# A change to a kernel

A Trainium2 kernel in raw Bass. Each change is traced through the code before it is run; then its result is given, and at the end why.

## The inputs

From the reference program:

~~~python
D_MODEL = 1024
BATCH = 1
SEQ = 4096
DEPTH = 1
N_MIXERS = 2
GRID_W = 64
N_FOURIER_GROUPS = 4
FOURIER_GROUP_DIM = D_MODEL // N_FOURIER_GROUPS
N_HEADS = 16
HEAD_DIM = D_MODEL // N_HEADS
WIN_ROWS = 8
WIN_COLS = 16
N_EXPERTS = 32
N_GROUPS = 4
EXPERTS_PER_GROUP = N_EXPERTS // N_GROUPS
TOP_K = 2
D_EXPERT = D_MODEL // 2
ROUTE_BLOCK = 256
DEEPNORM_ALPHA = (2 * DEPTH) ** 0.25
DEEPNORM_BETA = (8 * DEPTH) ** -0.25
LN_EPS = 1e-5
N_FOURIER_LAYERS = (DEPTH + N_MIXERS - 1) // N_MIXERS
N_NA_LAYERS = DEPTH // N_MIXERS
kernel_name = 'hybrid_fnet_natten_grouped_moe_deepnorm'
_drawn_inputs = setup_inputs
def setup_inputs(seed: int = 0) -> dict:
    key = jax.random.key(seed)
    ks = jax.random.split(key, 14)
    f32 = jnp.float32
    def nrm(k, shape, scale):
        return jax.random.normal(k, shape, f32) * scale
    d_inv = D_MODEL ** -0.5
    return {
        'x': nrm(ks[0], (BATCH, SEQ, D_MODEL), 1.0),
        'fourier_w_in': nrm(ks[1], (N_FOURIER_LAYERS, D_MODEL, D_MODEL), d_inv),
        'fourier_w_out': nrm(ks[2], (N_FOURIER_LAYERS, D_MODEL, D_MODEL), d_inv * DEEPNORM_BETA),
        'na_w_qkv': nrm(ks[3], (N_NA_LAYERS, D_MODEL, 3 * D_MODEL), d_inv),
        'na_rpb': nrm(ks[4], (N_NA_LAYERS, N_HEADS, 2 * WIN_ROWS - 1, 2 * WIN_COLS - 1), 0.02),
        'na_w_out': nrm(ks[5], (N_NA_LAYERS, D_MODEL, D_MODEL), d_inv * DEEPNORM_BETA),
        'router_w': nrm(ks[6], (D_MODEL, N_EXPERTS), d_inv),
        'router_b': nrm(ks[7], (N_EXPERTS,), 0.01),
        'expert_w_gate': nrm(ks[8], (DEPTH, N_EXPERTS, D_MODEL, D_EXPERT), d_inv),
        'expert_w_up': nrm(ks[9], (DEPTH, N_EXPERTS, D_MODEL, D_EXPERT), d_inv),
        'expert_w_down': nrm(ks[10], (DEPTH, N_EXPERTS, D_EXPERT, D_MODEL), D_EXPERT ** -0.5 * DEEPNORM_BETA),
        'ln_g': 1.0 + nrm(ks[11], (DEPTH, 2, D_MODEL), 0.02),
        'ln_b': nrm(ks[12], (DEPTH, 2, D_MODEL), 0.02),
    }
def setup_inputs(seed=0):
    import zlib
    import numpy as np
    out = dict(_drawn_inputs(seed))
    spreads = {}
    factors = {}
    for name, (base, spread) in spreads.items():
        noise = np.random.default_rng([zlib.crc32(name.encode()), seed]).standard_normal(out[name].shape)
        drawn = base * np.exp(spread * noise) if base else spread * noise
        out[name] = __import__('jax').numpy.asarray(drawn.astype(out[name].dtype))
    for name, factor in factors.items():
        out[name] = (out[name] * factor).astype(out[name].dtype)
    return out
~~~

## The kernel

This version passes the check below. Parts that the changes do not touch are left out, as marked.

~~~python
from contextlib import ExitStack
import numpy as np
import concourse.bass as bass
from concourse import mybir
P = 128
S, D = 4096, 1024
N2 = S // P
GROUP_DIM = 256
NG = D // GROUP_DIM
CH = D // P
HALF = 512
E, EG, EPG = 32, 4, 8
F = 512
FC = F // P
PAIRS = P // 2
GROUPS = PAIRS // 4
TILES = S // P
LANES = P // 2
UNIT, MIDDLE, NARROW = 320, 288, 256
LISTS = E + EG
CAP = 35 * P
FILL = 512
STARTS = -(-S // UNIT)
MAX_UNITS = 2 * S // UNIT + E
SLOTS = 6
PIECES, GU_PIECES = 12, 8
# ... lines 27 to 35 left out
I32 = mybir.dt.int32
# ... lines 37 to 39 left out
ds = bass.ds
# ... lines 41 to 78 left out
    before = (np.arange(P)[:, None] < np.arange(P)[None, :]) * 1.0
# ... lines 80 to 88 left out
    at, cols, off = {}, [], 0
# ... lines 90 to 96 left out
def own_wait(eng, sem, value, gate):
    eng.wait_ge(sem, value)
    eng.sem_inc(gate, 1)
PASSES = ((0, 0), (0, 1), (1, 0))
class Steps:
    def __init__(self, eng, sem):
        self.eng, self.sem, self.start, self.k = eng, sem, 0, 0
    def begin(self, start):
        self.start, self.k = start, 0
    def link(self, ins):
        self.k += 1
        ins.then_inc(self.sem, 1)
        self.eng.wait_ge(self.sem, self.start + self.k)
# ... lines 110 to 113 left out
def is_first(g, n=1):
    return isinstance(g, int) and g < n
def s2_base(g):
    if isinstance(g, int):
        return 0 if g == 0 else 4 if g == 1 else 8 * (g - 1)
    return 8 * g - 8
def tr_base(g):
    if isinstance(g, int) and g >= GROUPS - 1:
        return 8 * g if g == GROUPS - 1 else 8 * (GROUPS - 1) + 4
    return 8 * g + 4
# ... lines 124 to 127 left out
def rep_last(v, n):
    return bass.AP(v.tensor, v.offset, [list(d) for d in v.ap] + [[0, n]])
def trunk_kernel(nc, x, w_in, w_out, router_w, router_b, w_gate, w_up, w_down, ln_g, ln_b,
# ... lines 131 to 133 left out
    lists = nc.dram_tensor("token_lists", [LISTS * CAP + P, 2], I32).ap()
    acc = nc.dram_tensor("sums", [S + FILL + P, D], F32).ap()
    with ExitStack() as ctx:
        def at(name, kib, cols, dt=F32):
# ... lines 138 to 142 left out
            def take(self, name, cols, dt=F32):
                self.byte, lo = self.byte + (cols * 4 + 31) // 32 * 32, self.byte
                assert self.byte <= self.end, name
                return at(name, lo / 1024, cols, dt)
        def sem(name):
            return ctx.enter_context(nc.semaphore(name))
        A = [at("a_hi", 0, CH * D, F32R), at("a_lo", 32, CH * D, F32R)]
        B = [at("b_hi", 64, CH * D, F32R), at("b_lo", 96, CH * D, F32R)]
        A, B = ([v.rearrange("p (c n) -> p c n", c=CH) for v in w] for w in (A, B))
# ... lines 152 to 164 left out
        edge = [at("edge_hi", 176, D, F32R), at("edge_lo", 180, D, F32R)]
        edge = [v.rearrange("p (c n) -> p c n", c=CH) for v in edge]
# ... lines 167 to 173 left out
        grow = Row(192, 200)
# ... lines 175 to 194 left out
        keep = Row(200, 207.8)
        cst = keep.take("cst", consts.shape[1])
# ... lines 197 to 204 stand in the diff
        eps_c, eps2_c = eps[:, 0:1], eps[:, 1:2]
        rb = keep.take("rb", E)
        mid = keep.take("mid", CH * NG)
        lent3 = keep.take("lent3", 6, I32)
        lent_in_t, lent, pad_d = (lent3[:, 2 * i:2 * i + 2] for i in range(3))
# ... lines 210 to 220 left out
            return v
# ... lines 222 to 227 stand in the diff
        onehot = [small("onehot0", 2, E), small("onehot1", 2, E)]
        top = [small("top0", 2, EG), small("top1", 2, EG)]
        kmax, gsum, geq = (small(n, 2, EG) for n in ("kmax", "gsum", "geq"))
        gmax, gden = small("gmax", 2), small("gden", 2)
        gk, destf = small("gk", 2, 2), small("destf", 2, 3)
# ... lines 233 to 235 left out
        f1, ident, before, ones = (cview(n) for n in ("f1", "ident", "before", "ones"))
        first, firstg, ebase, ustep = (cview(n) for n in ("first", "firstg", "ebase", "ustep"))
        unit_c, expert_c = cview("unit"), cview("expert")
        zer = bass.AP(before.tensor, before.offset, [list(before.ap[0]), [0, LANES]])
# ... lines 240 to 246 stand in the diff
        rwv = rw.rearrange("p (c e) -> p c e", c=CH)
        w_in_s = w_in_t.rearrange("p (c n) -> p c n", c=CH)
# ... lines 249 to 258 left out
        xt = [v.rearrange("p (m c n) -> p m c n", m=2, c=CH) for v in xt_t]
        rows = rows_t.rearrange("p (b s d) -> p b s d", b=2, s=2)
        hT = hT_t.rearrange("p (c s n) -> p c s n", c=CH, s=2)
        xrow_s = [v.rearrange("p (d c) -> p c d", c=CH) for v in xrow]
        pairs = [ctx.enter_context(nc.psum_tensor(f"ps{i}", [P, D], F32)) for i in range(4)]
        bank = [pairs[i // 2][:, (i % 2) * HALF:(i % 2 + 1) * HALF] for i in range(8)]
# ... lines 265 to 270 stand in the diff
        psLtab = bank[4][0:1, 0:2 * P]
# ... lines 272 to 281 left out
        xj_ps, xj_ev = sem("xj_ps"), sem("xj_ev")
# ... lines 283 to 293 stand in the diff
        tab_ok = sem("tab_ok")
        utab_made, utab_ps = sem("utab_made"), sem("utab_ps")
        ab_ps, ab_hi, ab_lo, xl_ev = sem("ab_ps"), sem("ab_hi"), sem("ab_lo"), sem("xl_ev")
# ... lines 297 to 303 stand in the diff
        silu_ok, hid_ok, hh_ev, hl_ev, hch_ev, hcl_ev = (
            sem(n) for n in ("silu_ok", "hid_ok", "hh_ev", "hl_ev", "hch_ev", "hcl_ev"))
# ... lines 306 to 312 stand in the diff
        lents_in, batch_ok = sem("lents_in"), sem("batch_ok")
# ... lines 314 to 339 left out
        def ab_dst(j, part):
            return (B, A)[j // B_JOBS][part][:, j % B_JOBS // 2, j % 2 * HALF:(j % 2 + 1) * HALF]
        def s2_bank(jj):
# ... lines 343 to 348 stand in the diff
            return xt[part][:, m, 2 * jj:2 * jj + 2, :].rearrange("p c (q n) -> p c q n", q=2)
# ... lines 350 to 379 left out
        def _(sp):
# ... lines 381 to 443 left out
            def load_entries(row):
                sp.dma_start(ent_in[:, 0:2, :], lists[ds(row, NARROW), :].rearrange("(k p) w -> p k w", p=P)
                             ).then_inc(entries_in, 16)
# ... lines 447 to 453 stand in the diff
                return sp.value_load(ltab[:, ds(u, 1)], min_val=0, max_val=MAX_LN)
            def load_piece(u, e, j):
                if not is_first(u) or j >= SLOTS:
                    sp.wait_ge(wlo_ok, PIECES * u + j - SLOTS + 1)
# ... lines 458 to 468 stand in the diff
            own_wait(sp, ent_ok, 1, sp_gate)
# ... lines 470 to 478 stand in the diff
                    load_piece(u, e, j)
                    if j == 0:
                        tile = ln_slot(u)
                        own_wait(sp, lent_ok, u, sp_gate)
# ... lines 483 to 499 left out
        def _(pe):
# ... lines 501 to 584 left out
            def second_stage(g, i, b):
                base_j = s2_base(g)
                pe.wait_ge(yt_in[b], 32 * i + 32)
                for jj in range(4):
                    if jj < 2 and not is_first(g, 3):
                        pe.wait_ge(xj_ev, base_j - 1 + jj)
                    elif jj == 3:
                        pe.wait_ge(xj_ev, base_j + 1)
                        pe.wait_ge(xl_ev, 4 * g + 1)
                    for c in range(2):
                        for q in range(2):
                            lo = c * 256 + q * P
                            cc = 2 * jj + c
                            mm = nc.tensor.matmul(s2_bank(jj)[:, lo:lo + P],
# ... lines 599 to 620 stand in the diff
                    for s in range(2):
# ... lines 622 to 658 stand in the diff
                nc.tensor.matmul(r2, ones, msum[:, 0], start=True, stop=False)
                nc.tensor.matmul(r2, ones, msum[:, 1], start=False, stop=True).then_inc(rk_ps, 1)
            def group(g, i, b):
                pe.wait_ge(xj_ev, s2_base(g) + 4)
                pe.wait_ge(xl_ev, 4 * g + 4)
                if is_first(g):
                    pe.wait_ge(edge_ok, 2)
                product(g, 1, psQ, B, q_ev, q_ps, edge_row=is_first(g))
                if not is_first(g, 2):
                    turn_scores(g - 2)
                product(g, 0, psP, A, p_ev, p_ps)
                if not (isinstance(g, int) and g == GROUPS - 1):
                    second_stage(g + 1, i if b == 0 else i + 1, 1 - b)
                if not is_first(g, 2):
                    ranks(g - 2)
                if not is_first(g):
                    turn_rows(g - 1, 1 - b, tr_base(g))
                    router(g - 1, tr_base(g))
            second_stage(0, 0, 0)
            group(0, 0, 0)
            group(1, 0, 1)
# ... lines 680 to 693 stand in the diff
                                      start=True, stop=True)
            mm.then_inc(utab_ps, 1)
            pe.wait_ge(lcol_made, 1)
            for k in range(2):
                mm = nc.tensor.matmul(psLtab[:, k * P:(k + 1) * P], lcol[:, k:k + 1], ident,
# ... lines 699 to 706 left out
            def turn_x(k):
                for c in range(2 * k, 2 * k + 2):
                    for t in range(2):
                        lo = (c % 2) * NARROW + t * P
                        mm = nc.tensor.transpose(psT[k % 2][:, lo:lo + P], xrow_s[t][:, c, :], ident)
                mm.then_inc(x_ps, 1)
            def turn_xc():
# ... lines 714 to 716 left out
                mm.then_inc(xc_ps, 1)
            def gate_or_up(ps, w, k, n):
                for i, (l, r) in enumerate(PASSES):
                    for c in range(CH):
                        mm = nc.tensor.matmul(ps[k % 2][:, 0:n], w[l][:, c, k * P:(k + 1) * P],
                                              mxT[r][:, c, 0:n], start=(i == c == 0),
# ... lines 723 to 728 stand in the diff
                        pe.wait_ge(silu_ok, 4 * u + k - 1)
                    gate_or_up(psG, wg, k, n).then_inc(g_ps, 1)
                pe.wait_ge(wlo_ok, PIECES * u + GU_PIECES)
# ... lines 732 to 744 left out
            def down_c(u, h):
                cols = slice(h * HALF, (h + 1) * HALF)
                for r in range(2):
                    for c in range(FC):
                        mm = nc.tensor.matmul(psY[h], hidC[:, c, :], wd[r][:, c, cols],
                                              start=(r == c == 0), stop=(r == 1 and c == FC - 1))
# ... lines 751 to 760 stand in the diff
# ... lines 761 to 794 left out
                with pe.If(wide > 0):
# ... lines 796 to 800 left out
# ... lines 801 to 818 stand in the diff
        def _(act):
            def empty(dst, src, j):
                act.wait_ge(job_ps, j + 1)
                nc.scalar.copy(dst, src).then_inc(job_act, 1)
# ... lines 823 to 836 left out
            def empty_s2(g):
                for jj in range(4):
# ... lines 839 to 841 left out
                    a.then_inc(xj_ev, 1)
            def empty_turn(base_j, g):
                for jj in range(4):
                    act.wait_ge(xj_ps, base_j + jj + 1)
# ... lines 846 to 858 stand in the diff
                if not is_first(g):
                    empty_turn(tr_base(g), g - 1)
                    scores(g - 1)
                act.wait_ge(var_ok, g + 1)
                nc.scalar.activation(lnstd[:, 0:2], lnmv[:, 0:2, 1], ACT.Sqrt, bias=eps_c).then_inc(std_ok, 1)
# ... lines 864 to 877 left out
            def split(u, j):
                act.wait_ge(wraw_in[j % SLOTS], 16 * (PIECES // SLOTS * u + j // SLOTS + 1))
                nc.scalar.copy(piece(0, j), wraw[:, j % SLOTS, :]).then_inc(whi_ok, 1)
            def turn_x(u, k):
                act.wait_ge(x_ps, 4 * u + k + 1)
                nc.scalar.copy(mxT[0][:, 2 * k:2 * k + 2, 0:NARROW],
                               psT[k % 2].rearrange("p (c n) -> p c n", c=2)).then_inc(xh_ev, 1)
# ... lines 885 to 906 left out
            def unit(u, more):
# ... lines 908 to 937 left out
                with act.If(wide > 0):
                    y_cross(u, 0)
# ... lines 940 to 956 stand in the diff
# ... lines 957 to 962 left out
        def _(dve):
            step = Steps(dve, dve_step)
            link = step.link
# ... lines 966 to 972 stand in the diff
# ... lines 973 to 1006 left out
            def empty_s2(g):
                for jj in range(4):
# ... lines 1009 to 1012 left out
                    a.then_inc(xl_ev, 1)
            def statistics(src, s):
                nc.vector.bn_stats(lnst[:, s, 0, :], src[:, 0:HALF])
# ... lines 1016 to 1028 stand in the diff
                    a = nc.vector.tensor_tensor(rows[:, b, s, :], rows[:, b, s, :], psP[:, :], ALU.add)
                a.then_inc(p_ev, 1)
                dve.wait_ge(p_ev, g + 1)
                for s in range(2):
                    a = statistics(rows[:, b, s, :], s)
                a.then_inc(var_ok, 1)
            def rows_finish(g, b):
                dve.wait_ge(var_ok, g + 1)
                for s in range(2):
                    nc.vector.scalar_tensor_tensor(rows[:, b, s, :], rows[:, b, s, :], lnmv[:, s, 0:1], lng[:, :],
                                                   ALU.subtract, ALU.mult).then_inc(hg_ok, 1)
                dve.wait_ge(std_ok, g + 1)
                link(nc.vector.reciprocal(lnrs[:, 0:2], lnstd[:, 0:2]))
                for s in range(2):
                    dve.wait_ge(hg_ok, 2 * g + s + 1)
                    nc.vector.scalar_tensor_tensor(rows[:, b, s, :], rows[:, b, s, :], lnrs[:, s:s + 1], lnb[:, :],
                                                   ALU.mult, ALU.add).then_inc(h_ok, 1)
            def grp(v):
# ... lines 1047 to 1055 stand in the diff
                    link(nc.vector.tensor_reduce(top[k], grp(cur), AX, ALU.max))
                    link(nc.vector.tensor_tensor(grp(eq), grp(cur), rep_last(top[k], EPG), ALU.is_equal))
# ... lines 1058 to 1073 left out
                for k in range(2):
# ... lines 1075 to 1099 stand in the diff
                    link(nc.vector.tensor_reduce(
# ... lines 1101 to 1109 stand in the diff
                if not is_first(g, 2):
                    step.begin(2 * ROWS_STEPS + (ROUTE_STEPS + ROWS_STEPS) * (g - 2))
                    choose(g - 2)
                if not (isinstance(g, int) and g == GROUPS - 1):
# ... lines 1114 to 1123 stand in the diff
            dve.wait_ge(edge_read, 1)
            dve.wait_ge(edge_zero, 2)
            dve.wait_ge(xl_ev, 4)
            nc.vector.tensor_copy(edge[1][:, :, 0], xt[1][:, 1, :, 0].bitcast(F32)).then_inc(edge_read, 1)
            dve.wait_ge(edge_read, 2)
            nc.vector.tensor_copy(xt[1][:, 1, :, 0], zer[:, 0:CH]).then_inc(edge_ok, 1)
            dve.wait_ge(rb_in, 32)
            dve.wait_ge(ln_in, 32)
            group(0, 0, 0)
            group(1, 1, 0)
# ... lines 1134 to 1151 stand in the diff
            link(nc.vector.tensor_scalar_max(upick, upick, 1.0))
# ... lines 1153 to 1181 left out
            def turn_x(u, k):
                dve.wait_ge(xh_ev, 4 * u + k + 1)
                nc.vector.tensor_tensor(mxT[1][:, 2 * k:2 * k + 2, 0:NARROW],
                                        psT[k % 2].rearrange("p (c n) -> p c n", c=2),
                                        mxT[0][:, 2 * k:2 * k + 2, 0:NARROW].bitcast(F32),
                                        ALU.subtract).then_inc(xlo_ev, 1)
# ... lines 1188 to 1266 left out
            def unit(u, more):
# ... lines 1268 to 1304 left out
                with dve.If(wide > 0):
                    y_c(u, 0)
# ... lines 1307 to 1318 stand in the diff
            dve.wait_ge(ln2_in, 32)
# ... lines 1320 to 1345 left out
        def _(pool):
# ... lines 1347 to 1354 left out
            def fetch(g, i, b):
# ... lines 1356 to 1358 left out
                nc.gpsimd.tensor_copy(rowg[:, 2 * b:2 * b + 2], rowix[:, ds(2 * g, 2)]
                                      ).then_inc(rowg_ok, 1)
                own_wait(pool, rowg_ok, g + 1, pool_gate)
                for s in range(2):
                    pool.indirect_dma_start(
# ... lines 1364 to 1376 stand in the diff
                own_wait(pool, dest_ok, g + 1, pool_gate)
                for k in range(3):
# ... lines 1379 to 1386 stand in the diff
                    for dst in (hd, acc):
                        pool.indirect_dma_start(
                            dst, bass.IndirectOffsetOnAxis(ap=rowg[:, 2 * b + s:2 * b + s + 1], axis=0),
                            rows[:, b, s, :], None).then_inc(h_out[b], 16)
            def group(g, b, i):
# ... lines 1392 to 1403 stand in the diff
            pool.wait_ge(pad_out, 80)
# ... lines 1405 to 1408 left out
            with pool.Fori(1, GROUPS // 2 - 1) as i:
                for b in range(2):
# ... lines 1411 to 1425 stand in the diff
                    ).then_inc(xrow_in, 16)
# ... lines 1427 to 1432 stand in the diff
            def gathered(u):
# ... lines 1434 to 1439 stand in the diff
                                        yrow[t], None, compute_op=ALU.add).then_inc(done, 16)
            def turned(u):
                pool.wait_ge(x_ps, 4 * u + 4)
                own_wait(pool, xc_ps, u + 1, pool_gate)
            def ln_gather(u):
                if not is_first(u):
                    own_wait(pool, lrow_out, 16 * u, pool_gate)
                own_wait(pool, lent_in, 16 * u + 16, pool_gate)
                nc.gpsimd.tensor_copy(lent, lent_in_t).then_inc(lent_ok, 1)
                own_wait(pool, lent_ok, u + 1, pool_gate)
                pool.indirect_dma_start(lnrow, None, acc, bass.IndirectOffsetOnAxis(ap=lent[:, 0:1], axis=0)
                                        ).then_inc(lrow_in, 16)
# ... lines 1452 to 1455 left out
            def unit(u, ahead):
# ... lines 1457 to 1470 left out
                if ahead:
                    nc.gpsimd.tensor_copy(ent_now, ent_next).then_inc(entc_ok, 1)
                    own_wait(pool, entc_ok, u + 2, pool_gate)
                    ln_store(u + 1)
                if ahead == 2:
                    gathered(u + 2)
# ... lines 1477 to 1482 stand in the diff
            gathered(0)
            nc.gpsimd.tensor_copy(ent_now, ent_in).then_inc(ent_ok, 1)
            own_wait(pool, ent_ok, 1, entc_ok)
# ... lines 1486 to 1488 left out
            gather_c(1)
# ... lines 1490 to 1496 stand in the diff
            second_last = before_last(pool)
# ... lines 1498 to 1501 left out
            own_wait(pool, lrow_out, 16 * second_last + 32, pool_gate)
# ... lines 1503 to 1538 left out
~~~

## The check

Each version is built for the chip and then run in the instruction-level simulator with its race detector on. The run must end, and the outputs must be finite and agree with the reference within bounds. A version can fail by a data race, a semaphore race, a deadlock, NaN or inf, wrong values, a read of memory that it has not written, or a refusal by the build. The simulator fills memory that was never written with NaN and refuses most reads of bytes that still belong to an earlier tile. The race detector takes semaphore waits and drains, with what follows from them, as order. Queue order serves between TensorE's matmuls and transposes, except in the row-tile case below; on another engine it does not order a compute instruction's write after an earlier compute instruction's read, whatever the distance. It also counts as data races, when nothing orders them, two engines on one PSUM bank and 32-partition quadrant, reads included; two matmuls from different row tiles of one tiling mode into one bank and quadrant; and two Pool instructions in which different Q7 cores both read or both write the same 16 partitions, the cores being counted from each operand's start partition. A wait on an engine's compute instruction covers its earlier compute instructions. Most reads of SBUF or PSUM bytes last written under another tensor's name are refused, padding included.

## Change 1, to the kernel above

~~~diff
--- before.py
+++ after.py
@@ -197,8 +197,6 @@
         rowix = keep.take("rowix", TILES, I32)
         base = keep.take("base", LISTS)
         utab = keep.take("utab", 5 * LANES + 3, I32)[0:1, :]
-        desti = keep.take("desti", 6, I32)
-        payg = keep.take("payg", 12, I32)
         ent_t = [keep.take(n, 6, I32) for n in ("ent_in", "ent_next", "ent_now")]
         rowg = keep.take("rowg", 4, I32)
         eps = keep.take("eps", 2)
@@ -222,6 +220,8 @@
         lnst, lnmv = small("lnst", LB, 2, 6), small("lnmv", LB, 2)
         ln_cols = small("ln_cols", 3 * LB)
         lnstd, lnrs, lnsh = (ln_cols[:, LB * i:LB * i + LB] for i in range(3))
+        desti = [grow.take(f"desti{b}", 6, I32) for b in range(2)]
+        payg = [grow.take(f"payg{b}", 12, I32) for b in range(2)]
         scT = grow.take("scT", 2 * P)[0:E, :]
         sc, sel, sel2, eq = (small(n, 2, E) for n in ("sc", "sel", "sel2", "eq"))
         rank, msum = (small(n, 2, LISTS) for n in ("rank", "msum"))
@@ -240,7 +240,7 @@
         cs = cview("cs").rearrange("p (m k n) -> p m k n", m=2, k=2)
         alt = cview("alt").rearrange("p (g n) -> p g n", g=NG)
         m2t = m2s[:, :].rearrange("p (b q n) -> p b q n", b=2, q=2)
-        paygv = payg[:, :].rearrange("p (s k w) -> p s k w", s=2, k=3)
+        paygv = [v.rearrange("p (s k w) -> p s k w", s=2, k=3) for v in payg]
         lents = lents_t.rearrange("p (b w) -> p b w", w=2)
         ent = [v.rearrange("p (k w) -> p k w", w=2) for v in ent_t]
         ent_in, ent_next, ent_now = ent
@@ -265,6 +265,7 @@
         psP, psQ = pairs[0], pairs[1]
         psX = bank[4], bank[5], bank[7]
         psL, psS, psR = bank[6][0:E, 0:2 * P], bank[6][:, 2 * P:2 * P + 2 * E], bank[6][:, 3 * P:]
+        psL2, psS2, psR2 = bank[4][0:E, 0:2 * P], bank[4][:, 2 * P:2 * P + 2 * E], bank[4][:, 3 * P:]
         psG, psU = (bank[0], bank[1]), (bank[2], bank[3])
         psY, psT = (bank[4], bank[5]), (bank[6], bank[7])
         psTab = bank[0][0:1, 0:4 * P]
@@ -283,11 +284,11 @@
         q_ps, p_ps, q_ev, p_ev = (sem(n) for n in ("q_ps", "p_ps", "q_ev", "p_ev"))
         var_ok, std_ok, hg_ok, h_ok = (sem(n) for n in ("var_ok", "std_ok", "hg_ok", "h_ok"))
         h_out = [sem("h_out0"), sem("h_out1")]
-        lg_ps, sg_ok, st_ps, m_ok, rk_ps, rk_ev, gate_ok, dest_ok, list_out = (
-            sem(n) for n in ("lg_ps", "sg_ok", "st_ps", "m_ok", "rk_ps", "rk_ev", "gate_ok", "dest_ok",
-                             "list_out"))
+        lg_ps, sg_ok, st_ps, m_ok, rk_ps, rk_ev, gate_ok, dest_ok = (
+            sem(n) for n in ("lg_ps", "sg_ok", "st_ps", "m_ok", "rk_ps", "rk_ev", "gate_ok", "dest_ok"))
+        list_out, glist_out = ([sem(f"{n}{b}") for b in range(2)] for n in ("list_out", "glist_out"))
         pad_made, pad_out = sem("pad_made"), sem("pad_out")
-        ln_in, rowg_ok, payg_ok, made = (sem(n) for n in ("ln_in", "rowg_ok", "payg_ok", "made"))
+        ln_in, rowg_ok, payg_ok = (sem(n) for n in ("ln_in", "rowg_ok", "payg_ok"))
         dve_step = sem("dve_step")
         dve_gate, pool_gate, pe_gate = sem("dve_gate"), sem("pool_gate"), sem("pe_gate")
         edge_ok, edge_read, edge_zero = sem("edge_ok"), sem("edge_read"), sem("edge_zero")
@@ -297,7 +298,8 @@
         wraw_in = [sem(f"wraw_in{n}") for n in range(SLOTS)]
         whi_ok, wlo_ok = sem("whi_ok"), sem("wlo_ok")
         sp_gate = sem("sp_gate")
-        entries_in, ent_ok, entc_ok = sem("entries_in"), sem("ent_ok"), sem("entc_ok")
+        entries_in, entries_c_in, ent_ok, entc_ok = (
+            sem(n) for n in ("entries_in", "entries_c_in", "ent_ok", "entc_ok"))
         xrow_in, xcrow_in, y_out, yc_out = (sem(n) for n in ("xrow_in", "xcrow_in", "y_out", "yc_out"))
         g_ps, u_ps, x_ps, xc_ps, xh_ev, xch_ev, xlo_ev, xclo_ev = (
             sem(n) for n in ("g_ps", "u_ps", "x_ps", "xc_ps", "xh_ev", "xch_ev", "xlo_ev", "xclo_ev"))
@@ -306,7 +308,7 @@
         y0_ps, y1_ps, yc_ps, ya_ok, yd_ok, yx_ok, yc_ok = (
             sem(n) for n in ("y0_ps", "y1_ps", "yc_ps", "ya_ok", "yd_ok", "yx_ok", "yc_ok"))
         ln2_in = sem("ln2_in")
-        glist_out, lcol_made, ltab_ps, ltab_ok = (sem(n) for n in ("glist_out", "lcol_made", "ltab_ps", "ltab_ok"))
+        lcol_made, ltab_ps, ltab_ok = (sem(n) for n in ("lcol_made", "ltab_ps", "ltab_ok"))
         lent_in, lrow_in, lrow_out = sem("lent_in"), sem("lrow_in"), sem("lrow_out")
         lent_ok, lvar_ok, lstd_ok, lgain_ok, lfin_ok = (
             sem(n) for n in ("lent_ok", "lvar_ok", "lstd_ok", "lgain_ok", "lfin_ok"))
@@ -343,6 +345,8 @@
             return psX[jj % 3]
         def turn_bank(jj):
             return psX[(jj + 4) % 3]
+        def last_bank(jj):
+            return psX[1 + jj % 2]
         def s2_src(jj):
             return s2_bank(jj).rearrange("p (c q m n) -> p c q m n", c=2, q=2, m=2)
         def s2_dst(part, m, jj):
@@ -447,7 +451,7 @@
                 for h in range(2):
                     sp.dma_start(ent_in[h * LANES:(h + 1) * LANES, 2:3, :],
                                  lists[ds(row + NARROW, LANES), :].rearrange("(k p) w -> p k w", p=LANES)
-                                 ).then_inc(entries_in, 16)
+                                 ).then_inc(entries_c_in, 16)
             def load_ln_tile(m):
                 sp.dma_start(lent_in_t, lists[ds(ln_start(sp, m), P), :]).then_inc(lent_in, 16)
             def ln_slot(u):
@@ -458,11 +462,15 @@
                 w, h = (wg_v, wu_v, wd_v)[j // 4], j % 4
                 sp.dma_start(wraw[:, j % SLOTS:j % SLOTS + 1, :], w[:, ds(e, 1), h, :]
                              ).then_inc(wraw_in[j % SLOTS], 16)
+            sp.wait_ge(pad_out, 80)
+            sp.dma_start(lent_in_t, lists[E * CAP:E * CAP + P, :]).then_inc(lent_in, 16)
             sp.wait_ge(q_ps, GROUPS)
             for j in range(SLOTS):
                 load_piece(0, 0, j)
-            sp.wait_ge(list_out, 64 * GROUPS)
+            for b in range(2):
+                sp.wait_ge(list_out[b], 64 * (GROUPS // 2))
             load_entries(0)
+            own_wait(sp, xrow_in, 32, sp_gate)
             for j in range(SLOTS, PIECES):
                 load_piece(0, 0, j)
             sp.wait_ge(tab_ok, 1)
@@ -470,9 +478,9 @@
             load_entries(unit_row(sp, 1))
             sp.dma_start(lng2, bcast(ln_g[1], P)).then_inc(ln2_in, 16)
             sp.dma_start(lnb2, bcast(ln_b[1], P)).then_inc(ln2_in, 16)
-            sp.dma_start(lent_in_t, lists[E * CAP:E * CAP + P, :]).then_inc(lent_in, 16)
             sp.wait_ge(ltab_ok, 1)
-            own_wait(sp, glist_out, 32 * GROUPS, sp_gate)
+            for b in range(2):
+                own_wait(sp, glist_out[b], 32 * (GROUPS // 2), sp_gate)
             def load_unit(u, more):
                 e = unit_expert(sp, u)
                 for j in range(PIECES):
@@ -599,22 +607,24 @@
                                                   yt[:, b, q, cc * P:(cc + 1) * P],
                                                   m2t[:, b, q, :], start=True, stop=True)
                     mm.then_inc(xj_ps, 1)
+            def product_half(ps, m, w, h, edge_row=False):
+                cols = slice(h * HALF, (h + 1) * HALF)
+                if edge_row:
+                    for n, (l, r) in enumerate(PASSES):
+                        for c in range(CH):
+                            nc.tensor.matmul(ps[:, cols], edge[l][:, c, :], A[r][:, c, cols],
+                                             start=(n == 0 and c == 0), stop=False)
+                for n, (l, r) in enumerate(PASSES):
+                    for c in range(CH):
+                        mm = nc.tensor.matmul(ps[:, cols], xt[l][:, m, c, :], w[r][:, c, cols],
+                                              start=(n == 0 and c == 0 and not edge_row),
+                                              stop=(n == 2 and c == CH - 1))
+                return mm
             def product(g, m, ps, w, free, done, edge_row=False):
                 if not is_first(g):
                     pe.wait_ge(free, g)
-                for h in range(2):
-                    cols = slice(h * HALF, (h + 1) * HALF)
-                    if edge_row:
-                        for n, (l, r) in enumerate(PASSES):
-                            for c in range(CH):
-                                nc.tensor.matmul(ps[:, cols], edge[l][:, c, :], A[r][:, c, cols],
-                                                 start=(n == 0 and c == 0), stop=False)
-                    for n, (l, r) in enumerate(PASSES):
-                        for c in range(CH):
-                            mm = nc.tensor.matmul(ps[:, cols], xt[l][:, m, c, :], w[r][:, c, cols],
-                                                  start=(n == 0 and c == 0 and not edge_row),
-                                                  stop=(n == 2 and c == CH - 1))
-                mm.then_inc(done, 1)
+                product_half(ps, m, w, 0, edge_row)
+                product_half(ps, m, w, 1, edge_row).then_inc(done, 1)
             def turn_rows(g, b, base_j):
                 last = isinstance(g, int) and g >= GROUPS - 2
                 for hh in range(2):
@@ -622,37 +632,39 @@
                         jj = 2 * hh + s
                         if hh == 0:
                             pe.wait_ge(h_ok, 2 * g + 1 + s)
-                        if jj < 3:
-                            pe.wait_ge(xj_ev, base_j if last and jj == 0 else base_j - 2 + jj)
-                            if not last:
-                                pe.wait_ge(xl_ev, 4 * g + 10 + jj)
+                        if last:
+                            pe.wait_ge(xj_ev, base_j + max(jj - 1, 0))
+                        elif jj < 3:
+                            pe.wait_ge(xj_ev, base_j - 2 + jj)
+                            pe.wait_ge(xl_ev, 4 * g + 10 + jj)
                         else:
                             pe.wait_ge(xj_ev, base_j + 1)
+                        dst = (last_bank if last else turn_bank)(jj)
                         for c in range(4):
                             cc = 4 * hh + c
-                            mm = nc.tensor.transpose(turn_bank(jj)[:, c * P:(c + 1) * P],
+                            mm = nc.tensor.transpose(dst[:, c * P:(c + 1) * P],
                                                      rows[:, b, s, cc * P:(cc + 1) * P], ident)
                         mm.then_inc(xj_ps, 1)
-            def router(g, base_j):
+            def router(g, base_j, dst=psL):
                 if is_first(g):
                     pe.wait_ge(rb_in, 32)
-                else:
-                    pe.wait_ge(rk_ev, g)
+                elif dst is psL:
+                    pe.wait_ge(rk_ev, g - 1 if isinstance(g, int) and g == GROUPS - 1 else g)
                 for c in range(CH):
                     if c % 4 == 0:
                         pe.wait_ge(xj_ev, base_j + 2 + c // 2)
-                    mm = nc.tensor.matmul(psL, rwv[:, c, :], hT[:, c, :, :].rearrange("p s n -> p (s n)"),
+                    mm = nc.tensor.matmul(dst, rwv[:, c, :], hT[:, c, :, :].rearrange("p s n -> p (s n)"),
                                           start=(c == 0), stop=(c == CH - 1))
                 mm.then_inc(lg_ps, 1)
-            def turn_scores(g):
+            def turn_scores(g, dst=psS):
                 own_wait(pe, sg_ok, g + 1, pe_gate)
                 for s in range(2):
-                    mm = nc.tensor.transpose(psS[:, s * E:(s + 1) * E], scT[:, s * P:(s + 1) * P],
+                    mm = nc.tensor.transpose(dst[:, s * E:(s + 1) * E], scT[:, s * P:(s + 1) * P],
                                              ident[0:E, 0:E])
                 mm.then_inc(st_ps, 1)
-            def ranks(g):
+            def ranks(g, dst=psR):
                 pe.wait_ge(m_ok, g + 1)
-                r0, r1, r2 = (psR[:, i * LISTS:(i + 1) * LISTS] for i in range(3))
+                r0, r1, r2 = (dst[:, i * LISTS:(i + 1) * LISTS] for i in range(3))
                 nc.tensor.matmul(r0, before, msum[:, 0], start=True, stop=True)
                 nc.tensor.matmul(r1, before, msum[:, 1], start=True, stop=False)
                 nc.tensor.matmul(r1, ones, msum[:, 0], start=False, stop=True)
@@ -680,14 +692,24 @@
             with pe.Fori(1, GROUPS // 2 - 1) as i:
                 for b in range(2):
                     group(2 * i + b, i, b)
-            for b in range(2):
-                group(GROUPS - 2 + b, GROUPS // 2 - 1, b)
-            turn_scores(GROUPS - 2)
-            ranks(GROUPS - 2)
-            turn_rows(GROUPS - 1, 1, tr_base(GROUPS))
-            router(GROUPS - 1, tr_base(GROUPS))
-            turn_scores(GROUPS - 1)
-            ranks(GROUPS - 1)
+            g = GROUPS - 1
+            group(g - 1, GROUPS // 2 - 1, 0)
+            pe.wait_ge(xj_ev, s2_base(g) + 4)
+            pe.wait_ge(xl_ev, 4 * g + 4)
+            product(g, 1, psQ, B, q_ev, q_ps)
+            turn_scores(g - 2)
+            turn_rows(g - 1, 0, tr_base(g))
+            router(g - 1, tr_base(g), psL2)
+            ranks(g - 2)
+            pe.wait_ge(p_ev, g)
+            product_half(psP, 0, A, 0)
+            turn_scores(g - 1, psS2)
+            product_half(psP, 0, A, 1).then_inc(p_ps, 1)
+            ranks(g - 1, psR2)
+            turn_rows(g, 1, tr_base(GROUPS))
+            router(g, tr_base(GROUPS))
+            turn_scores(g)
+            ranks(g)
             pe.wait_ge(utab_made, 1)
             for k, col in enumerate((0, 1, 2, 6)):
                 mm = nc.tensor.matmul(psTab[:, k * P:(k + 1) * P], ucol[:, col:col + 1], ident,
@@ -723,6 +745,10 @@
                                               stop=(i == 2 and c == CH - 1))
                 return mm
             def first_products(u, n):
+                pe.wait_ge(xh_ev, 4 * u + 4)
+                pe.wait_ge(xlo_ev, 4 * u + 4)
+                pe.wait_ge(xch_ev, u + 1)
+                pe.wait_ge(xclo_ev, u + 1)
                 pe.wait_ge(wlo_ok, PIECES * u + 4)
                 for k in range(FC):
                     if k >= 2:
@@ -751,10 +777,6 @@
                 mm.then_inc(yc_ps, 1)
             def unit(u, more):
                 wide = unit_wide(pe, u)
-                pe.wait_ge(xh_ev, 4 * u + 4)
-                pe.wait_ge(xlo_ev, 4 * u + 4)
-                pe.wait_ge(xch_ev, u + 1)
-                pe.wait_ge(xclo_ev, u + 1)
                 full = unit_full(pe, u)
                 with pe.If(wide > 0):
                     with pe.If(full > 0):
@@ -801,18 +823,21 @@
                     down_c(u, 1)
                 with pe.Else():
                     pe.sem_inc(yc_ps, 2)
-            pe.wait_ge(xrow_in, 32)
-            turn_x(0)
-            turn_x(1)
-            for k in (2, 3):
-                pe.wait_ge(xlo_ev, k - 1)
-                turn_x(k)
-            pe.wait_ge(xlo_ev, 3)
+            def turn_first():
+                pe.wait_ge(xrow_in, 32)
+                turn_x(0)
+                turn_x(1)
+                for k in (2, 3):
+                    pe.wait_ge(xlo_ev, k - 1)
+                    turn_x(k)
             wide0 = unit_wide(pe, 0)
             with pe.If(wide0 > 0):
+                turn_first()
+                pe.wait_ge(xlo_ev, 3)
                 pe.wait_ge(xcrow_in, 16)
                 turn_xc()
             with pe.Else():
+                turn_first()
                 pe.sem_inc(xc_ps, 1)
             all_units(pe, unit)
         @block.scalar
@@ -846,13 +871,16 @@
                     if jj == 0 and not is_first(g):
                         act.wait_ge(lg_ps, g)
                     hh = jj // 2
+                    last = isinstance(g, int) and g >= GROUPS - 2
+                    src = (last_bank if last else turn_bank)(jj)
                     nc.scalar.copy(hT[:, 4 * hh:4 * hh + 4, jj % 2, :],
-                                   turn_bank(jj).rearrange("p (c n) -> p c n", c=4)).then_inc(xj_ev, 1)
+                                   src.rearrange("p (c n) -> p c n", c=4)).then_inc(xj_ev, 1)
             def scores(g):
                 act.wait_ge(lg_ps, g + 1)
                 if not is_first(g):
                     act.wait_ge(st_ps, g)
-                nc.scalar.activation(scT, psL, ACT.Sigmoid).then_inc(sg_ok, 1)
+                src = psL2 if isinstance(g, int) and g == GROUPS - 2 else psL
+                nc.scalar.activation(scT, src, ACT.Sigmoid).then_inc(sg_ok, 1)
             def group(g, b, last=False):
                 if not last:
                     empty_s2(g + 1)
@@ -940,17 +968,19 @@
                     y_cross(u, 1)
                 with act.Else():
                     act.sem_inc(yx_ok, 2)
+            for j in range(4):
+                split(0, j)
             empty_turn(tr_base(GROUPS), GROUPS - 1)
             scores(GROUPS - 1)
-            for j in range(4):
+            act.wait_ge(p_ps, GROUPS)
+            for j in range(4, SLOTS):
                 split(0, j)
-            act.wait_ge(p_ps, GROUPS)
-            for j in range(4, GU_PIECES):
-                split(0, j)
+            act.wait_ge(tab_ok, 1)
             for k in range(4):
                 turn_x(0, k)
-            act.wait_ge(tab_ok, 1)
             take_xc(0)
+            for j in range(SLOTS, GU_PIECES):
+                split(0, j)
             all_units(act, unit)
             def deviation(t, b):
                 act.wait_ge(fn_ok, t + 1)
@@ -966,7 +996,6 @@
             nc.vector.memset(eps_c, EPS)
             nc.vector.memset(eps2_c, EPS / ALPHA ** 2)
             nc.vector.memset(base[:, :], 0.0)
-            nc.vector.memset(payg.bitcast(F32), 0.0).then_inc(made, 1)
             dve.wait_ge(pad_made, 3)
             nc.vector.tensor_scalar(padl[0], padl[0], FILL - 1, S, ALU.bitwise_and, ALU.bitwise_or
                                     ).then_inc(pad_made, 1)
@@ -1016,13 +1045,14 @@
                 link(nc.vector.bn_stats(lnst[:, s, 1, :], src[:, HALF:D]))
                 dve.sem_inc(dve_gate, 1)
                 return nc.vector.bn_aggr(lnmv[:, s, :], lnst[:, s].rearrange("p h w -> p (h w)"))
-            def rows_ready(g, b, i):
+            def rows_cross(g, b, i):
                 dve.wait_ge(q_ps, g + 1)
                 dve.wait_ge(rows_in[b], 32 * i + 32)
                 nc.vector.scalar_tensor_tensor(rows[:, b, 0, :], rows[:, b, 0, :], ALPHA,
                                                psQ[:, :], ALU.mult, ALU.add)
                 nc.vector.scalar_tensor_tensor(rows[:, b, 1, :], rows[:, b, 1, :], ALPHA,
                                                psQ[:, :], ALU.mult, ALU.subtract).then_inc(q_ev, 1)
+            def rows_ready(g, b):
                 dve.wait_ge(p_ps, g + 1)
                 dve.wait_ge(q_ev, g + 1)
                 for s in range(2):
@@ -1047,9 +1077,9 @@
                 return v.rearrange("p s (g j) -> p s g j", j=EPG)
             first_g = bass.AP(first.tensor, first.offset,
                               [list(first.ap[0]), [0, 2], [EPG, EG], [1, EPG]])
-            def choose(g):
+            def choose(g, src=psS):
                 dve.wait_ge(st_ps, g + 1)
-                link(nc.vector.tensor_copy(sc.rearrange("p s e -> p (s e)"), psS))
+                link(nc.vector.tensor_copy(sc.rearrange("p s e -> p (s e)"), src))
                 link(nc.vector.tensor_tensor(sel, sc, rep_mid(rb[:, :], 2), ALU.add))
                 cur = sel
                 for k in range(2):
@@ -1075,25 +1105,24 @@
                     link(nc.vector.tensor_tensor(grp(onehot[k]), grp(onehot[k]),
                                                  rep_last(msum[:, :, E:LISTS], EPG), ALU.mult))
                 nc.vector.tensor_tensor(msum[:, :, 0:E], onehot[0], onehot[1], ALU.add).then_inc(m_ok, 1)
-            def take_ranks(g):
+            def take_ranks(g, src=psR):
                 dve.wait_ge(rk_ps, g + 1)
                 link(nc.vector.tensor_tensor(
-                    rank, psR[:, 0:2 * LISTS].rearrange("p (s e) -> p s e", s=2),
+                    rank, src[:, 0:2 * LISTS].rearrange("p (s e) -> p s e", s=2),
                     rep_mid(base[:, :], 2), ALU.add))
-                nc.vector.tensor_tensor(base[:, :], base[:, :], psR[:, 2 * LISTS:3 * LISTS],
+                nc.vector.tensor_tensor(base[:, :], base[:, :], src[:, 2 * LISTS:3 * LISTS],
                                         ALU.add).then_inc(rk_ev, 1)
                 dve.wait_ge(rk_ev, g + 1)
                 link(nc.vector.tensor_tensor(rank, rank, rep_mid(ebase, 2), ALU.add))
-            def place(g):
+            def place(g, b, used):
                 for k in range(2):
                     link(nc.vector.tensor_tensor(eq, sc, onehot[k], ALU.mult))
                     link(nc.vector.tensor_reduce(gk[:, :, k], eq, AX, ALU.add))
                 link(nc.vector.tensor_tensor(gden, gk[:, :, 0], gk[:, :, 1], ALU.add))
                 link(nc.vector.tensor_scalar(gden, gden, ALPHA, None, ALU.mult))
                 link(nc.vector.reciprocal(gden, gden))
-                if not is_first(g):
-                    dve.wait_ge(list_out, 64 * g)
-                nc.vector.tensor_tensor(paygv[:, :, 0:2, 1].bitcast(F32), gk, rep_last(gden, 2),
+                dve.wait_ge(list_out[b], 64 * used)
+                nc.vector.tensor_tensor(paygv[b][:, :, 0:2, 1].bitcast(F32), gk, rep_last(gden, 2),
                                         ALU.mult).then_inc(gate_ok, 1)
                 for k in range(2):
                     link(nc.vector.tensor_tensor(eq, rank[:, :, 0:E], onehot[k], ALU.mult))
@@ -1101,9 +1130,8 @@
                         destf[:, :, k], eq, AX, ALU.add))
                 link(nc.vector.tensor_tensor(geq, rank[:, :, E:LISTS], msum[:, :, E:LISTS], ALU.mult))
                 link(nc.vector.tensor_reduce(destf[:, :, 2], geq, AX, ALU.add))
-                if not is_first(g):
-                    dve.wait_ge(glist_out, 32 * g)
-                nc.vector.tensor_copy(desti[:, :], destf.rearrange("p s k -> p (s k)")).then_inc(dest_ok, 1)
+                dve.wait_ge(glist_out[b], 32 * used)
+                nc.vector.tensor_copy(desti[b], destf.rearrange("p s k -> p (s k)")).then_inc(dest_ok, 1)
                 dve.wait_ge(dest_ok, g + 1)
             ROWS_STEPS, ROUTE_STEPS = 3, 36
             def group(g, b, i):
@@ -1114,10 +1142,11 @@
                     empty_s2(g + 1)
                 if not is_first(g, 2):
                     take_ranks(g - 2)
-                rows_ready(g, b, i)
+                rows_cross(g, b, i)
+                rows_ready(g, b)
                 rows_finish(g, b)
                 if not is_first(g, 2):
-                    place(g - 2)
+                    place(g - 2, b, i - 1)
                 if not is_first(g, 2):
                     assert step.k == ROUTE_STEPS + ROWS_STEPS, step.k
             empty_s2(0)
@@ -1134,18 +1163,27 @@
             with dve.Fori(1, GROUPS // 2 - 1) as i:
                 for b in range(2):
                     group(2 * i + b, b, i)
-            for b in range(2):
-                group(GROUPS - 2 + b, b, GROUPS // 2 - 1)
+            g = GROUPS - 1
+            group(g - 1, 0, GROUPS // 2 - 1)
             def split(u, j):
                 dve.wait_ge(whi_ok, PIECES * u + j + 1)
                 nc.vector.tensor_tensor(piece(1, j), wraw[:, j % SLOTS, :], piece(0, j).bitcast(F32),
                                         ALU.subtract).then_inc(wlo_ok, 1)
-            for g in (GROUPS - 2, GROUPS - 1):
-                choose(g)
-                take_ranks(g)
-                place(g)
+            step.begin(2 * ROWS_STEPS + (ROUTE_STEPS + ROWS_STEPS) * (g - 2))
+            rows_cross(g, 1, GROUPS // 2 - 1)
+            choose(g - 2)
+            take_ranks(g - 2)
+            place(g - 2, 1, GROUPS // 2 - 2)
+            choose(g - 1, psS2)
+            rows_ready(g, 1)
+            rows_finish(g, 1)
+            take_ranks(g - 1, psR2)
+            place(g - 1, 0, GROUPS // 2 - 1)
             for j in range(2):
                 split(0, j)
+            choose(g)
+            take_ranks(g)
+            place(g, 1, GROUPS // 2 - 1)
             link(nc.vector.tensor_tensor(
                 cmp, rep_last(base[:, 0:E], STARTS), rep_mid(ustep, E), ALU.is_gt))
             link(nc.vector.tensor_reduce(upick, cmp, AX, ALU.add))
@@ -1307,12 +1345,14 @@
                     y_c(u, 1)
                 with dve.Else():
                     dve.sem_inc(yc_ok, 2)
-            for j in range(2, GU_PIECES):
+            for j in range(2, SLOTS):
                 split(0, j)
             ln_tiles()
             for k in range(4):
                 turn_x(0, k)
             take_xc(0)
+            for j in range(SLOTS, GU_PIECES):
+                split(0, j)
             ln_table()
             dve.sem_inc(yd_ok, 2)
             dve.sem_inc(yc_ok, 2)
@@ -1364,13 +1404,12 @@
                         rows[:, b, s, :], None, x,
                         bass.IndirectOffsetOnAxis(ap=rowg[:, 2 * b + s:2 * b + s + 1], axis=0)
                     ).then_inc(rows_in[b], 16)
-            def list_tokens(g):
-                if not is_first(g):
-                    pool.wait_ge(list_out, 64 * g)
-                    own_wait(pool, glist_out, 32 * g, pool_gate)
-                nc.gpsimd.tensor_copy(paygv[:, :, 0:2, 0], rep_last(rowix[:, ds(2 * g, 2)], 2)
+            def list_tokens(g, b, used):
+                pool.wait_ge(list_out[b], 64 * used)
+                own_wait(pool, glist_out[b], 32 * used, pool_gate)
+                nc.gpsimd.tensor_copy(paygv[b][:, :, 0:2, 0], rep_last(rowix[:, ds(2 * g, 2)], 2)
                                       ).then_inc(payg_ok, 1)
-                nc.gpsimd.tensor_copy(paygv[:, :, 2, :], rep_last(rowix[:, ds(2 * g, 2)], 2)
+                nc.gpsimd.tensor_copy(paygv[b][:, :, 2, :], rep_last(rowix[:, ds(2 * g, 2)], 2)
                                       ).then_inc(payg_ok, 1)
                 pool.wait_ge(payg_ok, 2 * g + 2)
                 pool.wait_ge(gate_ok, g + 1)
@@ -1379,8 +1418,8 @@
                     for s in range(2):
                         j = 3 * s + k
                         pool.indirect_dma_start(
-                            lists, bass.IndirectOffsetOnAxis(ap=desti[:, j:j + 1], axis=0),
-                            payg[:, 2 * j:2 * j + 2], None).then_inc(list_out if k < 2 else glist_out, 16)
+                            lists, bass.IndirectOffsetOnAxis(ap=desti[b][:, j:j + 1], axis=0),
+                            payg[b][:, 2 * j:2 * j + 2], None).then_inc((list_out if k < 2 else glist_out)[b], 16)
             def store_h(g, b):
                 own_wait(pool, h_ok, 2 * g + 2, pool_gate)
                 for s in range(2):
@@ -1392,12 +1431,9 @@
                 last = isinstance(g, int) and g == GROUPS - 1
                 if not (is_first(g) or last):
                     fetch(g + 1, i if b == 0 else i + 1, 1 - b)
-                if last:
-                    store_h(g, b)
                 if not is_first(g, 2):
-                    list_tokens(g - 2)
-                if not last:
-                    store_h(g, b)
+                    list_tokens(g - 2, b, i - 1)
+                store_h(g, b)
             pool.wait_ge(ix_in, 16)
             pool.wait_ge(ab_ps, AB_JOBS)
             pool.wait_ge(ln_in, 32)
@@ -1411,15 +1447,15 @@
                     group(2 * i + b, b, i)
             for b in range(2):
                 group(GROUPS - 2 + b, b, GROUPS // 2 - 1)
-            list_tokens(GROUPS - 2)
-            list_tokens(GROUPS - 1)
+            list_tokens(GROUPS - 2, 0, GROUPS // 2 - 1)
+            list_tokens(GROUPS - 1, 1, GROUPS // 2 - 1)
             pool.wait_ge(p_ps, GROUPS)
             for b in range(2):
                 pool.wait_ge(h_out[b], 64 * (GROUPS // 2))
             pool.wait_ge(xj_ps, tr_base(GROUPS) + 4)
             pool.wait_ge(lg_ps, GROUPS)
             def gather(u):
-                own_wait(pool, entries_in, 48 * u + 48, pool_gate)
+                own_wait(pool, entries_in, 16 * u + 16, pool_gate)
                 for t in range(2):
                     pool.indirect_dma_start(
                         xrow[t], None, hd, bass.IndirectOffsetOnAxis(ap=ent_in[:, t, 0:1], axis=0)
@@ -1427,6 +1463,7 @@
             def gather_c(u):
                 wide = unit_wide(pool, u)
                 with pool.If(wide > 0):
+                    own_wait(pool, entries_c_in, 32 * u + 32, pool_gate)
                     pool.indirect_dma_start(
                         xrow[2], None, hd, bass.IndirectOffsetOnAxis(ap=ent_in[0:LANES, 2, 0:1], axis=0)
                     ).then_inc(xcrow_in, 16)
@@ -1434,6 +1471,7 @@
                 wide = unit_wide(pool, u)
                 with pool.If(wide > 0):
                     own_wait(pool, xcrow_in, 16 * wides_to(pool, u), pool_gate)
+                own_wait(pool, entries_c_in, 32 * u + 32, pool_gate)
                 own_wait(pool, xrow_in, 32 * u + 32, pool_gate)
             def scatter(t, n, done):
                 pool.indirect_dma_start(acc, bass.IndirectOffsetOnAxis(ap=ent_now[0:n, t, 0:1], axis=0),
@@ -1477,6 +1515,7 @@
                     nc.gpsimd.tensor_copy(ent_next, ent_in).then_inc(ent_ok, 1)
                     own_wait(pool, ent_ok, u + 3, pool_gate)
                     ln_gather(u + 2)
+            ln_gather(0)
             gather(0)
             pool.wait_ge(tab_ok, 1)
             gather_c(0)
@@ -1490,7 +1529,6 @@
             gathered(1)
             nc.gpsimd.tensor_copy(ent_next, ent_in).then_inc(ent_ok, 1)
             own_wait(pool, ent_ok, 2, pool_gate)
-            ln_gather(0)
             pool.sem_inc(batch_ok, 1)
             ln_store(0)
             ln_gather(1)
~~~

### Trace

1. Inventory, in diff order.
- `desti`, `payg` leave `keep` and become two copies each in `grow`. `paygv` becomes a list.
- `psL2/psS2/psR2` alias bank 4.
- `list_out`, `glist_out` become per parity. `made` goes. `entries_c_in` is new. `last_bank` gives banks 5 and 7.
- SP: the dummy-slot load of `lent_in_t` moves up behind `pad_out`. There is a new wait on `xrow_in`, and per-parity list waits.
- PE: `product_half`, a new tail for groups 14 and 15, waits moved into `first_products`, and `turn_first` inside both branches.
- ACT: new banks, splits reordered, `tab_ok` earlier.
- DVE: the `payg` memset is gone, `rows_cross` is split off, and the tail is reordered.
- Pool: `list_tokens` by parity, `store_h` last, split entry waits, `ln_gather(0)` first.

2. Removed memset: is every byte of `payg[b]` written before a DMA reads it? The layout is (s, k, w) = 2·3·2. Pool writes `[:, :, 0:2, 0]` and `[:, :, 2, :]`, and DVE writes `[:, :, 0:2, 1]`. That makes 4+4+4 = 12 words. `pool.wait_ge(payg_ok, 2 * g + 2)` and `gate_ok` order both before the DMAs.

3. Space: `keep` shrinks by 96 bytes and `grow` gains 2·32+2·64 = 192 bytes. The other `grow` takes are partly left out, so no total can be formed. Tensors that later alias 192–200 KiB are left out too.

4. Parity counts. Each group adds 64 to `list_out[b]` and 32 to `glist_out[b]`.
- Trip i=1, b=0 handles group 0 with used=0, so both waits ask for 0.
- Trip i=4, b=1 handles group 7; groups 1, 3, 5 precede it, and used=3.
- Group 14 handles 12 with used=6 (0,2,..,10), group 15 handles 13 with used=6, and the tail handles 14 and 15 with used=7.
- The totals are 512 each, which SP's `64 * (GROUPS // 2)` asks for.

Could a later increment meet an earlier wait? Pool issues the next DMAs of a parity only after `gate_ok`, which DVE raises behind its own `list_out[b]` wait. `desti[b]` is rewritten after both waits. Two groups' list writes may now overlap in time, but ranks give them distinct rows.

5. PE tail numbers, g=15. `tr_base(15)`=120, `tr_base(16)`=124. Group 14 leaves `xj_ps` at 116+4=120.
- `turn_rows(14)` waits `xj_ev` 120, 120, 121, 122 for banks 5, 7, 5, 7. Bank 5 is reused at jj=2 after the copy that raises 121, and bank 7 after 122.
- For `turn_rows(15)` the waits are 124, 124, 125, 126.
- DVE's reads of stage-two banks are covered by `pe.wait_ge(xl_ev, 4 * g + 4)` = 64.

ACT picks `last_bank` by the same test, g ≥ 14. Group 13's copy keeps `turn_bank` on both sides.

6. Bank 4. `router(14)` writes `psL2` after `xj_ev` ≥ 122, so stage two (jj 0 and 3) and turn 13 (jj 2) are emptied. ACT reads it and raises `sg_ok`=15, and `turn_scores(14, psS2)` waits for that. DVE copies `psS2`, then raises `m_ok`=15, which `ranks(14, psR2)` waits for. While DVE reads bank 4, PE is on banks 0–1 or 5 and 7. No two engines meet in that bank. The Trainium skill's PSUM page warns that reads against reads collide too; ACT's read ends before `st_ps`, so DVE's follows it.

7. Bank 6. `router(15)` waits `rk_ev` 14, not 15. Is that enough? Group 14 no longer uses bank 6; its last reader is `take_ranks(13)`, which raises 14. `ranks(13)` itself waits `m_ok` 14, after the score copy. The counter fits.

8. Accumulation bits. Between the halves of P stands `turn_scores(14, psS2)` in bank 4. P's first half is complete in bank 0 and the second begins with `start` in bank 1, so no open group shares a bank.

9. DVE steps. Group 14 begins at 6+39·12=474 and ends at 513, and the tail begins at 6+39·13=513. The tail runs 36+3+36+36 = 111 links; the old one ran 39+72 = 111. Any later continuation starts equal.

10. Deadlock in the tail. DVE `rows_cross(15)` needs `q_ps` 16, which PE gives first. `choose(13)` needs `st_ps` 14, next on PE. `take_ranks(13)` needs `router(14)` passed, which needs `h_ok` 30 from group 14 and ACT's copies. `place(13)` needs old lists. `choose(14)` needs `st_ps` 15, which PE issues before the second half of P. `rows_ready(15)` needs `p_ps` 16. PE then waits `m_ok` 15, already raised. Pool's `list_tokens(13)` before `store_h(15)` needs `gate_ok` 14, raised before rows 15. The chain ends.

11. Early splits. ACT writes `piece(0, 0..3)` before `empty_turn(15)`. Are A and B still being read? ACT has passed `var_ok` 16, which DVE raises after `p_ps` 16, so all products are done. DVE's `split(0, 0..1)` also follows `p_ps` 16. Overlays of the pieces on anything but the products' operands are left out. `sc`, `onehot` and `msum` are rewritten by `choose(15)` only after `take_ranks(14)` and `place(14)`.

12. SP's new wait on `xrow_in` 32: Pool's `gather(0)` needs `entries_in` 16, issued just before, and `ln_gather(0)` needs `lent_in` 16, issued earlier still. Pieces 6..11 then need `wlo_ok` 1..6. DVE gives 2, then 3..6 from `range(2, SLOTS)`, and ACT gives `whi_ok` 6 before its `tab_ok` wait. Splits 6 and 7 follow `take_xc` on both engines, and nothing before them needs piece 6. No ring forms.

13. Entry semaphores. One DMA raises `entries_in` by 16 and two raise `entries_c_in` by 32. `gather` asks 16u+16, while `gather_c` and `gathered` ask 32u+32. The copy of all of `ent_in` stands after `gathered`, and SP reloads after `ent_ok`, so the third column is covered even when the unit is not wide.

14. The early read `lists[E * CAP:E * CAP + P, :]`: does a group list write those rows? The last wait before it is `pad_out` 80. `lists` holds `LISTS * CAP + P` rows, one spare tile of P, and slot 0 must be a dummy because no token's sum is complete at unit 0. The base in `ebase` is left out. The passing code read these rows before its `glist_out` wait, which fits a spare tile but does not prove it.

15. `ln_gather(0)` now runs after `p_ps`, `h_out` 512, `xj_ps` 128 and `lg_ps` 16. It writes `lnrow`, whose place is left out. Live data then is partly in `grow` and `keep`, and the printed lines show no overlap.

16. PE reads `unit_wide(pe, 0)` before `xlo_ev`. The preceding `lcol_made` wait covers earlier DVE work; the writer of `utab` is left out, but `ln_tiles()` stands after the table code. `turn_first` runs once on either branch, so `x_ps` rises by 4. The moved `xh_ev`/`xlo_ev`/`xch_ev`/`xclo_ev` waits precede the first product in `first_products`.

17. Weighing. No printed line yields a fault. What remains possible, first the step 14 rows, then hidden overlays of `lnrow`, the pieces and `grow`, is unproved. The riskiest new access is bank 4's reuse for group 14, closed by `own_wait(pe, sg_ok, g + 1, pe_gate)` and `pe.wait_ge(m_ok, g + 1)`. The forecast is that the version passes.

Verdict before the run: it passes the check (chance of passing: 75 in 100).

### Result

The version passed the check. It also gave the right result on a Trainium2 chip.

## Why change 1 passed

A near version failed with a semaphore race:

~~~text
SemaphoreRace: Pool (I-7254) waits for semaphore $141 list_out >= 832, which can be met by Pool (I-7181) (incremented it to 784), Pool (I-7184) (incremented it to 800), Pool (I-7187) (incremented it to 816), Pool (I-7190) (incremented it to 832) and also by Pool (I-7222) (incremented it to 848), Pool (I-7225) (incremented it to 864), Pool (I-7228) (incremented it to 880), Pool (I-7231) (incremented it to 896): on hardware the wait may pass after either.
~~~

From that version to this one (the hunks that bear on the fault; 3 others are left out):

~~~diff
--- before.py
+++ after.py
@@ -285,7 +285,7 @@
         var_ok, std_ok, hg_ok, h_ok = (sem(n) for n in ("var_ok", "std_ok", "hg_ok", "h_ok"))
         h_out = [sem("h_out0"), sem("h_out1")]
-        lg_ps, sg_ok, st_ps, m_ok, rk_ps, rk_ev, gate_ok, dest_ok, list_out = (
-            sem(n) for n in ("lg_ps", "sg_ok", "st_ps", "m_ok", "rk_ps", "rk_ev", "gate_ok", "dest_ok",
-                             "list_out"))
+        lg_ps, sg_ok, st_ps, m_ok, rk_ps, rk_ev, gate_ok, dest_ok = (
+            sem(n) for n in ("lg_ps", "sg_ok", "st_ps", "m_ok", "rk_ps", "rk_ev", "gate_ok", "dest_ok"))
+        list_out, glist_out = ([sem(f"{n}{b}") for b in range(2)] for n in ("list_out", "glist_out"))
         pad_made, pad_out = sem("pad_made"), sem("pad_out")
         ln_in, rowg_ok, payg_ok = (sem(n) for n in ("ln_in", "rowg_ok", "payg_ok"))
@@ -1113,5 +1115,5 @@
                 dve.wait_ge(rk_ev, g + 1)
                 link(nc.vector.tensor_tensor(rank, rank, rep_mid(ebase, 2), ALU.add))
-            def place(g, b):
+            def place(g, b, used):
                 for k in range(2):
                     link(nc.vector.tensor_tensor(eq, sc, onehot[k], ALU.mult))
@@ -1120,7 +1122,5 @@
                 link(nc.vector.tensor_scalar(gden, gden, ALPHA, None, ALU.mult))
                 link(nc.vector.reciprocal(gden, gden))
-                free = g - 1 if isinstance(g, int) else g
-                if not is_first(g):
-                    dve.wait_ge(list_out, 64 * free)
+                dve.wait_ge(list_out[b], 64 * used)
                 nc.vector.tensor_tensor(paygv[b][:, :, 0:2, 1].bitcast(F32), gk, rep_last(gden, 2),
                                         ALU.mult).then_inc(gate_ok, 1)
@@ -1131,6 +1131,5 @@
                 link(nc.vector.tensor_tensor(geq, rank[:, :, E:LISTS], msum[:, :, E:LISTS], ALU.mult))
                 link(nc.vector.tensor_reduce(destf[:, :, 2], geq, AX, ALU.add))
-                if not is_first(g):
-                    dve.wait_ge(glist_out, 32 * free)
+                dve.wait_ge(glist_out[b], 32 * used)
                 nc.vector.tensor_copy(desti[b], destf.rearrange("p s k -> p (s k)")).then_inc(dest_ok, 1)
                 dve.wait_ge(dest_ok, g + 1)
@@ -1148,5 +1147,5 @@
                 rows_finish(g, b)
                 if not is_first(g, 2):
-                    place(g - 2, b)
+                    place(g - 2, b, i - 1)
                 if not is_first(g, 2):
                     assert step.k == ROUTE_STEPS + ROWS_STEPS, step.k
@@ -1175,15 +1174,15 @@
             choose(g - 2)
             take_ranks(g - 2)
-            place(g - 2, 1)
+            place(g - 2, 1, GROUPS // 2 - 2)
             choose(g - 1, psS2)
             rows_ready(g, 1)
             rows_finish(g, 1)
             take_ranks(g - 1, psR2)
-            place(g - 1, 0)
+            place(g - 1, 0, GROUPS // 2 - 1)
             for j in range(2):
                 split(0, j)
             choose(g)
             take_ranks(g)
-            place(g, 1)
+            place(g, 1, GROUPS // 2 - 1)
             link(nc.vector.tensor_tensor(
                 cmp, rep_last(base[:, 0:E], STARTS), rep_mid(ustep, E), ALU.is_gt))
@@ -1406,9 +1405,7 @@
                         bass.IndirectOffsetOnAxis(ap=rowg[:, 2 * b + s:2 * b + s + 1], axis=0)
                     ).then_inc(rows_in[b], 16)
-            def list_tokens(g, b):
-                free = g - 1 if isinstance(g, int) else g
-                if not is_first(g):
-                    pool.wait_ge(list_out, 64 * free)
-                    own_wait(pool, glist_out, 32 * free, pool_gate)
+            def list_tokens(g, b, used):
+                pool.wait_ge(list_out[b], 64 * used)
+                own_wait(pool, glist_out[b], 32 * used, pool_gate)
                 nc.gpsimd.tensor_copy(paygv[b][:, :, 0:2, 0], rep_last(rowix[:, ds(2 * g, 2)], 2)
                                       ).then_inc(payg_ok, 1)
@@ -1423,5 +1420,5 @@
                         pool.indirect_dma_start(
                             lists, bass.IndirectOffsetOnAxis(ap=desti[b][:, j:j + 1], axis=0),
-                            payg[b][:, 2 * j:2 * j + 2], None).then_inc(list_out if k < 2 else glist_out, 16)
+                            payg[b][:, 2 * j:2 * j + 2], None).then_inc((list_out if k < 2 else glist_out)[b], 16)
             def store_h(g, b):
                 own_wait(pool, h_ok, 2 * g + 2, pool_gate)
@@ -1436,5 +1433,5 @@
                     fetch(g + 1, i if b == 0 else i + 1, 1 - b)
                 if not is_first(g, 2):
-                    list_tokens(g - 2, b)
+                    list_tokens(g - 2, b, i - 1)
                 store_h(g, b)
             pool.wait_ge(ix_in, 16)
@@ -1451,6 +1448,6 @@
             for b in range(2):
                 group(GROUPS - 2 + b, b, GROUPS // 2 - 1)
-            list_tokens(GROUPS - 2, 0)
-            list_tokens(GROUPS - 1, 1)
+            list_tokens(GROUPS - 2, 0, GROUPS // 2 - 1)
+            list_tokens(GROUPS - 1, 1, GROUPS // 2 - 1)
             pool.wait_ge(p_ps, GROUPS)
             for b in range(2):
~~~

The easiest place to break was the reuse of the two-deep `desti[b]` and `payg[b]`: groups g-1 and g may both have list DMAs in flight. The version gives each parity its own counters, `.then_inc((list_out if k < 2 else glist_out)[b], 16)`. Before group 14 it waits `list_out[0]` at 64·7 = 448, which groups 0, 2, …, 12 supply exactly. Parity 0 gets no more until group 14's own DMAs, issued behind that wait.

The near version had one `list_out` and, in the unrolled tail, `free = g - 1`. For g = 14 the wait is 64·13 = 832. The message shows the increments to 784–832, by count group 12's, and those to 848–896, by count group 13's. Nothing made group 13's DMAs wait for group 12's, so group 13's increments could fill the count while group 12's DMA still read its buffers. `list_tokens(13)` waits 768 with group 12's DMAs issued; the message does not name it.

The deciding rule is in the message and on the Trainium skill's DMA page: two DMAs in flight that share a semaphore can satisfy a wait meant for the first; the page's cure is one for each in-flight slot. The near version was not run on a chip.

The trace in hindsight. The forecast was right. Step 4 decided it, with parity counts 6, 6, 7 and 7.

Step 6, "PE is on banks 0–1 or 5 and 7": `router(15)` and `turn_scores(15)` may be writing bank 6 while `take_ranks(14, psR2)` reads bank 4; the banks still differ.

Step 10, "already raised": nothing orders `m_ok` 15 before PE reaches its wait. It is harmless, since `choose(14)` does not need `ranks(14)`.

Step 14, "fits a spare tile": the read starts at E·CAP = 143360, where the spare tile lies; the group lists start at E·CAP + P.

Steps 3, 11, 14, 15 and 16 rested partly on left-out lines (space, overlays, `ebase`, `lnrow`, the writer of `utab`); the pass settles these doubts for the checker, and the correct chip run shows no harm there.

To carry over. When a buffer reused by DMAs is doubled so that two groups' DMAs may be in flight and a wait is meant for one group's alone, check that each slot has its own completion semaphore and that each wait equals the full count that slot's earlier users supply, unrolled tail groups included.
